# A change to a kernel

A Trainium2 kernel in raw Bass. Each change is traced through the code before it is run; then its result is given, and at the end why.

## The inputs

From the reference program:

~~~python
D_MODEL = 1024
BATCH = 1
SEQ = 512
DEPTH = 1
POOL_WINDOWS = (2, 4, 8, 16)
POOL_GROUPS = len(POOL_WINDOWS)
POOL_GROUP_DIM = D_MODEL // 16
POOL_WIDTH = POOL_GROUPS * POOL_GROUP_DIM
ATTN_PATTERNS = ((128, 1), (512, 4), (2048, 16))
N_ATTN_GROUPS = len(ATTN_PATTERNS)
HEAD_DIM = 64
HEADS_PER_GROUP = 4
N_ATTN_HEADS = N_ATTN_GROUPS * HEADS_PER_GROUP
ATTN_WIDTH = N_ATTN_HEADS * HEAD_DIM
ATTN_OUT_WIDTH = HEADS_PER_GROUP * HEAD_DIM
ROPE_THETA = 10000.0
BLOCK = 128
N_BRANCHES = 2
IN_WIDTH = POOL_WIDTH + 3 * ATTN_WIDTH + N_BRANCHES * D_MODEL
D_FF = ((8 * D_MODEL // 3 + 255) // 256) * 256
N_MOD = 9
EPS = 1e-6
DEPTH_2 = 2
N_MIXERS = 2
N_CONV_LAYERS = (DEPTH_2 + N_MIXERS - 1) // N_MIXERS
N_ATTN_LAYERS = DEPTH_2 // N_MIXERS
CONV_WIDTH = 3
N_HEADS = 16
KV_LATENT = 128
N_IDX_HEADS = 8
IDX_DIM = 64
TOPK_MAX = 256
Q_BLOCK = 128
ATTN_IN_WIDTH = N_HEADS * KV_LATENT + KV_LATENT + N_IDX_HEADS * IDX_DIM + IDX_DIM + N_IDX_HEADS
N_BUCKETS = 32
def setup_inputs(seed=0):
    out = dict(first_inputs(seed))
    for name, value in second_inputs(seed + 1).items():
        if name != "x":
            out[name + "_2"] = value
    return out
def setup_inputs(seed=0):
    import zlib
    import numpy as np
    out = dict(_drawn_inputs(seed))
    spreads = {}
    factors = {'g_norm_ffn1': 4.297,
     'g_norm_mix': 4.205,
     'pool_scale': 2.729,
     'g_norm_ffn2': 4.483,
     'kv_norm_g_2': 8.0,
     'kidx_ln_g_2': 8.0,
     'kidx_ln_b_2': 8.0,
     'router_bg_2': 6.78,
     'router_be_2': 8.0}
    for name, (base, spread) in spreads.items():
        noise = np.random.default_rng([zlib.crc32(name.encode()), seed]).standard_normal(out[name].shape)
        drawn = base * np.exp(spread * noise) if base else spread * noise
        out[name] = __import__('jax').numpy.asarray(drawn.astype(out[name].dtype))
    for name, factor in factors.items():
        out[name] = (out[name] * factor).astype(out[name].dtype)
    return out
~~~

## The kernel

This version passes the check below. Parts that the changes do not touch are left out, as marked.

~~~python
from contextlib import ExitStack
import numpy as np
import concourse.bass as bass
from concourse import mybir
F32 = mybir.dt.float32
I32 = mybir.dt.int32
U32 = mybir.dt.uint32
F32R = mybir.dt.float32r
ALU = mybir.AluOpType
ACT = mybir.ActivationFunctionType
AXX = mybir.AxisListType.X
P = 128
SEQ = 512
D = 1024
KT = D // P
# ... lines 16 to 29 left out
IDX_DIM = 64
# ... lines 31 to 39 left out
WIN = 64
SLOTS = PAIRS + WIN
MAX_ROUNDS = SEQ // WIN
# ... lines 43 to 59 left out
for _name, _n in (("ident", P), ("causal", P), ("before", P), ("slot", PAIRS), ("lane", 2 * WIN), ("invf", 1), ("lanecol", 1),
# ... lines 61 to 65 left out
def constants():
# ... lines 67 to 75 left out
    put("lane", np.broadcast_to(np.arange(2 * WIN) % WIN, (P, 2 * WIN)))
# ... lines 77 to 96 left out
    put("lanecol", p % WIN)
# ... lines 98 to 105 left out
        self.eng, self.sem, self.n = eng, sem, 0
# ... lines 107 to 111 left out
def build(nc, A, out):
    with ExitStack() as ctx:
# ... lines 114 to 116 left out
        def sem(name):
            if name not in _sems:
                _sems[name] = ctx.enter_context(nc.semaphore(name))
            return _sems[name]
# ... lines 121 to 138 left out
        ones = sb("ones", [P, P])
# ... lines 140 to 146 left out
        gpart = sb("gpart", [P, 4, KT])
# ... lines 148 to 151 left out
        bank = [ctx.enter_context(nc.psum_tensor(f"bank{i}", [P, 512], F32)) for i in range(8)]
        ident = keep[:, CC["ident"]:CC["ident"] + P]
        causal = keep[:, CC["causal"]:CC["causal"] + P]
        before = keep[:, CC["before"]:CC["before"] + P]
# ... lines 156 to 158 left out
        lane = keep[:, CC["lane"]:CC["lane"] + 2 * WIN]
# ... lines 160 to 211 left out
        TB = area(26624, 3, SEQ)
# ... lines 213 to 232 left out
        XW = area(21504, 2, KT, WIN)
        SA = area(22528, 2, 2 * WIN)
        HB = area(22784, 2, 2 * WIN)
        HM = area(23040, 2, 2 * WIN)
# ... lines 237 to 304 left out
        def ada_chunks(n):
            for _ in range(n):
# ... lines 307 to 310 left out
        def steps_before(a):
            return ADA_STEPS * (a // 2) if isinstance(a, int) and a < ADA_FIRST else a * ADA_STEPS - ADA_STEPS * (ADA_FIRST // 2)
# ... lines 313 to 400 left out
        def high(i):
            which, n = splits[i]
            _, nk, cols, _, _ = streams[which][n]
# ... lines 404 to 438 left out
        def chunk(which, n):
            _, nk, cols, _, _ = streams[which][n]
# ... lines 441 to 443 left out
        ATT = dict(mm=16, s=16, max=16, e=16, ri=16, p=16, tp=8, pt=8, pv=16, y=8)
# ... lines 445 to 450 left out
        def _(sp):
            def load(which, n):
                src, nk, cols, _, _ = streams[which][n]
                slot = slots[which][n]
                sp.dma_start(wview(slot, nk, cols), src).then_inc(sem(f"w_{slot}"), 16)
            def matrix(layer, j, e, q, s):
                w = ("exp_w1", "exp_w3", "exp_w2")[j]
                one = A[w][layer, e:e + 1] if isinstance(e, int) else A[w][layer, bass.ds(e, 1)]
                slot = 3 * (s % 2) + j
                nk, cols = (KT, D_EXP) if j < 2 else (2, D)
                sp.wait_ge(sem(f"moe{layer}_{('ab', 'ab', 'y')[j]}"), q * 2 + (s - 1))
                rows = one.rearrange("a (p k) n -> p (a k) n", p=P)
                sp.dma_start(wview(slot, nk, cols), rows).then_inc(sem(f"w_m{layer}{slot}"), 16)
            def experts(layer, e, q):
                for s in (1, 2):
                    matrix(layer, 0, e + s, q, s)
                    matrix(layer, 1, e + s, q, s)
                    matrix(layer, 2, e + (s - 1), q, s - 1)
# ... lines 469 to 476 left out
            for layer in range(2):
                used = last_use["ab"[layer]]
                for slot in (0, 1, 3, 4, 2, 5):
# ... lines 480 to 484 left out
                    one = A[w][layer, slot // 3]
                    rows = one.rearrange("(p k) n -> p k n", p=P)
                    sp.dma_start(wview(slot, nk, cols), rows).then_inc(sem(f"w_m{layer}{slot}"), 16)
                sp.wait_ge(sem("moe_plan"), layer + 1)
                rounds = sp.value_load(plan[0:1, 0:1], min_val=1, max_val=MAX_ROUNDS)
                half = EXPERTS // 2
                for j in range(3):
                    matrix(layer, j, 2, 1, 0)
                for j, e, q, s in ((0, 3, 1, 1), (1, 3, 1, 1), (2, 3, 1, 1), (0, 4, 1, 2), (1, 4, 1, 2)):
                    matrix(layer, j, e, q, s)
                with sp.Fori(0, rounds) as j:
                    with sp.Fori(2, half - 1) as i:
                        experts(layer, i * 2, j * half + i)
                    for m, s in ((0, 1), (1, 1), (2, 0), (2, 1)):
                        matrix(layer, m, EXPERTS - 2 + s, j * half + (half - 1), s)
                    with sp.If(j + 1 < rounds):
                        for m in range(2):
                            matrix(layer, m, 0, j * half + half, 0)
                        experts(layer, 0, j * half + half)
                        experts(layer, 2, j * half + (half + 1))
                if layer == 0:
# ... lines 506 to 519 left out
        def _(pool):
            st = Steps(pool, sem("pool_step"))
            st.did(pool.memset(ones[:], 1.0))
# ... lines 523 to 540 left out
            pool.dma_start(gpart[:], lnrows[0:4].rearrange("v (p k) -> p v k", p=P)).then_inc(sem("ln_vectors"), 16)
# ... lines 542 to 565 left out
            st.did(pool.tensor_tensor(PD[0:64, 0], PS2[0:64, 0, N], PRC[0:64, 0], ALU.mult))
            st.wait()
            st.did(pool.tensor_tensor(PD[64:P, 0], PS4[64:P, 0, N], PRC[64:P, 0], ALU.mult))
            st.wait()
            st.did(pool.tensor_tensor(PS2[:, 1, N], PS4[:, 1, N], PS4[:, 1, 12:524], ALU.add))
            st.wait()
            st.did(pool.tensor_tensor(PD[0:64, 1], PS2[0:64, 1, N], PRC[0:64, 1], ALU.mult))
            st.wait()
            st.did(pool.tensor_tensor(PS4[64:P, 1, N], PS2[64:P, 1, N], PS2[64:P, 1, 8:520], ALU.add))
            st.wait()
            st.did(pool.tensor_tensor(PD[64:P, 1], PS4[64:P, 1, N], PRC[64:P, 1], ALU.mult))
            st.wait()
            pool.tensor_tensor(PD, PD, PB[:, :, N], ALU.subtract).then_inc(sem("pool_d"), 1)
            for layer in range(2):
                xw, a_b = sem(f"moe{layer}_xw"), sem(f"moe{layer}_ab")
                for t in range(2):
                    pool.wait_ge(sem("xt"), 4 * layer + t + 1)
                    pool.tensor_tensor(grouped(XTL, t), byrow(t), grouped(XTH, t).bitcast(F32), ALU.subtract)\
                        .then_inc(sem("xt_low"), 1)
                pool.wait_ge(sem("moe_tail"), layer + 1)
                pool.wait_ge(sem("moe_plan"), layer + 1)
                n = pool.value_load(plan[0:1, 1:2], min_val=EXPERTS // 2, max_val=MAX_ROUNDS * EXPERTS // 2)
# ... lines 588 to 597 stand in the diff
                pool.wait_ge(sem("moe_swtp"), 8 * layer + 8)
                for v, row in enumerate((layer, 2 + layer) + ((5, 7) if layer else ())):
                    pool.dma_start(ROWS[:, v], lnrows[row].partition_broadcast(P)).then_inc(sem("ln_vectors"), 16)
                with pool.Fori(2, n) as i:
                    for s in range(2):
                        pool.wait_ge(a_b, i * 2 + (s - 1))
                        window(i * 2 + s, s)
                pool.wait_ge(sem("ln_vectors"), 160 if layer else 64)
                for t in range(TT):
                    st.did(pool.tensor_tensor(HT[:, t], HT[:, t], ROWS[:, 0], ALU.mult))
                for t in range(TT):
                    if t == 0:
                        st.wait()
                    pool.tensor_tensor(HT[:, t], HT[:, t], ROWS[:, 1], ALU.add).then_inc(sem("resid"), 1)
                if layer == 0:
                    pool.wait_ge(sem("ht"), 16)
                    pool.dma_start(ROW2, lnrows[4].partition_broadcast(P)).then_inc(sem("ln_vectors"), 16)
                    pool.dma_start(BKT[0:BUCKETS], A["consts"][0:BUCKETS, CC["bucket"]:CC["bucket"] + 640])\
                        .then_inc(sem("bias_dma"), 16)
                    pool.dma_start(RB[0:BUCKETS], A["rel_bias"]).then_inc(sem("bias_dma"), 16)
                    pool.wait_ge(sem("vb"), 2)
# ... lines 619 to 634 left out
        def _(act):
            st = Steps(act, sem("act_step"))
            A_ = nc.scalar.activation
            act.dma_start(par[:], A["params"]).then_inc(sem("par"), 16)
            act.dma_start(keep[:], A["consts"][:, 0:N_KEEP]).then_inc(sem("keep"), 16)
            def evac(dst, src, s):
                A_(dst, src, ACT.Copy).then_inc(sem(s), 1)
            act.wait_ge(sem("par"), 16)
            A_(csil[:], par[:, PC["c"]:PC["c"] + KT], ACT.Silu).then_inc(sem("csil"), 1)
            act.wait_ge(sem("x_in"), 16)
            for t in range(TT):
                st.did(A_(U[:, 2 * t:2 * t + 2], xtok[:, t].rearrange("p (a b) -> p a b", a=2), ACT.Square,
# ... lines 647 to 649 left out
            A_(small[:, 56:57], epsc[:, 0:1], ACT.Sqrt)
            A_(small[:, 48:52], small[:, 60:64], ACT.Sqrt, scale=1.0 / D, bias=epsc[:, 0:1]).then_inc(sem("root"), 1)
            for k in range(KT):
                act.wait_ge(sem("x_tp"), k + 1)
                evac(H[:, k], bank[k % 4][:], "x_h")
            def weights_high(i, j=None, more=0):
# ... lines 656 to 661 left out
                A_(buf, ring[:, slots[which][n], 0:nk * cols], ACT.Copy).then_inc(sem("w_high"), 1)
            def tile_high(dst, src):
                A_(dst, src, ACT.Copy).then_inc(sem("t_high"), 1)
# ... lines 665 to 683 left out
            def squares(i, tiles):
                for k in tiles:
                    act.wait_ge(sem("h"), 8 * (i - 1) + k + 1)
                    A_(U[:, k], H[:, k], ACT.Square).then_inc(sem("squares"), 1)
            def norm(i, shift, split=False):
                if i == 0:
                    weights_high(0)
                else:
                    A_(small[:, 56:57], epsc[:, 0:1], ACT.Sqrt)
                    squares(i, range(4, KT))
                    act.wait_ge(sem("sumsq"), i)
                    A_(small[:, 48:52], bank[0][:, 0:4], ACT.Sqrt, scale=1.0 / D, bias=epsc[:, 0:1])\
# ... lines 696 to 698 left out
                for k in range(KT):
                    act.wait_ge(sem("normed"), 8 * i + k + 1)
                    if split:
                        A_(UP[0][:, k], U[:, k], ACT.Identity, bias=shift(k)).then_inc(sem("t_high"), 1)
# ... lines 703 to 705 left out
                    A_(U[:, k], U[:, k], ACT.Identity, bias=shift(k)).then_inc(sem("u"), 1)
# ... lines 707 to 712 left out
            def ffn(i):
                a, silu, base, s0 = sem("ffn_a"), sem("ffn_silu"), FT * i, split_at[f"ffn{i}"]
                def tile(j, r):
                    act.wait_ge(a, j + (base + 1))
                    dst = G[:, j] if isinstance(j, int) else G[:, bass.ds(j, 1)].rearrange("p a s -> p (a s)")
                    A_(dst, bank[2 * (r % 2)][:], ACT.Silu).then_inc(silu, 1)
# ... lines 719 to 737 left out
            def deviation(j, t):
                act.wait_ge(sem("mv"), 4 * j + t + 1)
                A_(SD[:, t:t + 1], MV[:, t, 1:2], ACT.Sqrt, bias=epsc[:, 1:2]).then_inc(sem("sd"), 1)
            def lifted(j, t):
                act.wait_ge(sem("lt"), 8 * j + 2 * t + 1)
                for k in range(4):
                    x = A_(U[:, k, P * t:P * t + P], turned_banks(j, t)[0][:, P * k:P * k + P], ACT.Identity,
                           scale=ln_col(j, "g", k), bias=ln_col(j, "b", k))
# ... lines 746 to 749 left out
            def layer_norm(j):
                A_(small[:, 56:57], epsc[:, 1:2], ACT.Sqrt)
# ... lines 752 to 756 left out
                    if j in (0, 2):
                        rounded_tokens(j, t - 1)
                if j < 3:
                    lifted(j, 3)
                if j in (0, 2):
                    rounded_tokens(j, 3)
            def moe(l):
                A_(BEFORE, before, ACT.Copy).then_inc(sem("moe_ge"), 1)
                A_(ONES, ones[:], ACT.Copy).then_inc(sem("moe_ge"), 1)
                act.wait_ge(sem("moe_m"), 2 * l + 1)
                for t in range(TT):
                    A_(RK[:, 96 + 8 * t:104 + 8 * t], LG[:, t, 0:GROUPS], ACT.Exp, bias=RK[:, 64 + t:65 + t],
                       accum_out=RK[:, 68 + t:69 + t]).then_inc(sem("moe_ge"), 1)
                act.wait_ge(sem("moe_m"), 2 * l + 2)
                A_(RK[:, 76:80], RK[:, 72:76], ACT.Exp).then_inc(sem("moe_ge"), 1)
                act.wait_ge(sem("ln_vectors"), 32)
                def gate_part(e, s):
                    act.wait_ge(sem(f"moe{l}_ab"), e + 1)
                    A_(SA[:, s], bank[s][:, 0:P], ACT.Silu).then_inc(sem(f"moe{l}_silu"), 1)
                def turned(e, s):
                    act.wait_ge(sem(f"moe{l}_tp"), e + 1)
                    evac(HM[:, s], bank[2 + s][:, 0:P], f"moe{l}_ht")
# ... lines 779 to 795 stand in the diff
                turned(1, 1)
                act.wait_ge(sem("moe_wrow"), l + 1)
                for c in range(2):
                    evac(WROW[0:2, c], bank[6 + c][0:2, :], "moe_wrow_out")
                gate_part(2, 0)
                with act.Fori(2, n) as i:
                    turned(i * 2 - 2, 0)
                    gate_part(i * 2 - 1, 1)
                    turned(i * 2 - 1, 1)
                    gate_part(i * 2, 0)
                but_last, last = ends(act)
                turned(but_last, 0)
                gate_part(last, 1)
                turned(last, 1)
                act.wait_ge(sem("moe_wslot"), l + 1)
                for g in range(16):
                    act.wait_ge(sem("moe_ystp"), 16 * l + g + 1)
                    half, s = g // 8, g % 8
                    A_(YSH[half][:, s], bank[g % 4][:], ACT.Copy, scale=WSLOT[:, 16 + s:17 + s]).then_inc(sem("moe_ysh"), 1)
            norm(0, lambda k: mod[:, k:k + 1], True)
            act.wait_ge(sem("side_tp"), 1)
            evac(LROW[0:64], bank[7][0:64, 0:P], "side_out")
# ... lines 818 to 820 left out
            A_(sinT, TB[:, 0], ACT.Sin).then_inc(sem("tables"), 1)
            A_(cosT, TB[:, 1], ACT.Sin).then_inc(sem("tables"), 1)
# ... lines 823 to 841 left out
            for k in range(2):
                act.wait_ge(sem("yp_mm"), k + 1)
                A_(YP[:, k], bank[6 + k][:], ACT.Copy, scale=col("pool_scale", k)).then_inc(sem("yp"), 1)
            def branch_gate(g):
                act.wait_ge(sem("mix_tile"), MIX + g + 1)
                A_(GT[:, g], bank[7][:], ACT.Sigmoid).then_inc(sem("mix_evac"), 1)
            def exponential(p):
                for s in range(2):
                    u = 2 * p + s
                    act.wait_ge(sem("att_max"), u + 1)
                    A_(S1[:, u % 4], S1[:, u % 4], ACT.Exp, bias=small[:, u:u + 1],
                       accum_out=small[:, 16 + u:17 + u]).then_inc(sem("att_e"), 1)
            def scaled(p):
                for s in range(2):
                    u = 2 * p + s
                    act.wait_ge(sem("att_ri"), u + 1)
                    A_(S1[:, u % 4], S1[:, u % 4], ACT.Copy, scale=small[:, 32 + u:33 + u]).then_inc(sem("att_p"), 1)
            def turned(p):
                act.wait_ge(sem("att_tp"), p + 1)
                act.wait_ge(sem("att_pv"), 2 * p)
                for s in range(2):
                    st.did(A_(PT1[:, s, 0:512], bank[4 + s][:], ACT.Copy))
                A_(PT1[:, :, 512:768], bank[6][:].rearrange("p (s n) -> p s n", s=2), ACT.Copy).then_inc(sem("att_pt"), 1)
# ... lines 865 to 867 left out
            for p in range(1, 8):
# ... lines 869 to 871 left out
                turned(p - 1)
# ... lines 873 to 875 left out
            turned(7)
# ... lines 877 to 906 left out
            moe(0)
# ... lines 908 to 916 left out
            A_(DS[:, 216:224], DS[:, 192:200], ACT.Sqrt).then_inc(sem("sdev"), 1)
            def query(h):
                act.wait_ge(sem("dsa_q"), h + 1)
                A_(Q2[:, h], query_bank(h)[:], ACT.Copy, scale=-LATENT ** -0.5).then_inc(sem("q2"), 1)
# ... lines 921 to 927 left out
            for qb in range(1, TT):
                for h in range(IDX_HEADS):
# ... lines 930 to 932 left out
                    A_(IR[:, m % 2, 0:(qb + 1) * P], bank[m % 4][:, 0:(qb + 1) * P], ACT.Relu,
                       scale=IDX_DIM ** -0.5).then_inc(sem("idx_relu"), 1)
# ... lines 935 to 940 left out
            for i in range(len(units) + 3):
                if i < len(units):
                    n = (units[i][0] + 1) * P
                    act.wait_ge(sem("att_max"), ATT["max"] + i + 1)
                    A_(S2[:, i % 4, 0:n], S2[:, i % 4, 0:n], ACT.Exp, scale=-1.0, bias=DS[:, i:i + 1],
                       accum_out=DS[:, 64 + i:65 + i]).then_inc(sem("att_e"), 1)
                if 0 <= i - 1 < len(units):
# ... lines 948 to 950 left out
                    A_(S2[:, u % 4, 0:n], S2[:, u % 4, 0:n], ACT.Copy, scale=DS[:, 128 + u:129 + u])\
                        .then_inc(sem("att_p"), 1)
                if i >= 3:
                    u = i - 3
                    n = (units[u][0] + 1) * P
                    if u % 2 == 0:
# ... lines 957 to 959 left out
                        A_(probs(u), bank[2][:, 0:n].rearrange("p (j q) -> p j q", q=P), ACT.Copy)\
# ... lines 961 to 967 left out
            moe(1)
            layer_norm(3)
        @block.vector
        def _(dve):
# ... lines 972 to 978 left out
            def ada(n, a, r, more=0, buf=AC):
                landed(dve, "a", n, more)
                if not isinstance(a, int) or a >= ADA_FIRST:
# ... lines 982 to 996 left out
            def ada_mod(a, r, at=4):
                dve.wait_ge(sem("ada_mm"), a + 1)
                if isinstance(a, int):
# ... lines 1000 to 1071 left out
            def ffn(i):
                b, g, silu, base, s0 = sem("ffn_b"), sem("ffn_g"), sem("ffn_silu"), FT * i, split_at[f"ffn{i}"]
                def tile(j, r):
                    dve.wait_ge(silu, j + (base + 1))
                    dve.wait_ge(b, j + (base + 1))
                    dst = G[:, j] if isinstance(j, int) else G[:, bass.ds(j, 1)].rearrange("p a s -> p (a s)")
# ... lines 1078 to 1163 left out
            def angles():
                dve.wait_ge(sem("rows"), 16 * 12)
                ang, k1, turn = TB[:, 0], TB[:, 1], TB[:, 2]
# ... lines 1167 to 1178 left out
                seq(TSc(turn, k1, float(np.pi), float(-2 * np.pi), ALU.is_gt, ALU.mult))
                seq(TTn(k1, k1, turn, ALU.add))
# ... lines 1181 to 1324 left out
            def moe(l):
# ... lines 1326 to 1394 left out
                for j in range(MAX_ROUNDS):
                    st.did(TSc(REM[:, 64 * j:64 * j + 64], cnt, lanecol, float(WIN * j), ALU.subtract, ALU.is_gt))
                    st.did(TSc(STI[:, 64 * j:64 * j + 64], startf, float(WIN * j), float(PAIRS), ALU.add, ALU.min))
                seq(nc.vector.tensor_reduce(first_of[:, 0:1], cnt, AXX, ALU.max))
                seq(TSc(plan[:, 2:3], first_of[:, 0:1], float(WIN - 1), None, ALU.add))
# ... lines 1400 to 1412 left out
                for j, w in enumerate((w0, w1)):
                    TTn(WH[:, TT * j:TT * j + TT, 1], w, WH[:, TT * j:TT * j + TT, 0].bitcast(F32), ALU.subtract)\
                        .then_inc(sem("moe_wsplit"), 1)
                dve.wait_ge(sem("moe_plan"), l + 1)
                n = dve.value_load(plan[0:1, 1:2], min_val=EXPERTS // 2, max_val=MAX_ROUNDS * EXPERTS // 2)
                def hidden(e, s):
                    dve.wait_ge(sem(f"moe{l}_silu"), e + 1)
                    m = REM[:, e:e + 1] if isinstance(e, int) else REM[:, bass.ds(e, 1)]
                    STT(out=HB[:, s], in0=SA[:, s], scalar=m, in1=bank[s][:, P:2 * P],
                        op0=ALU.mult, op1=ALU.mult).then_inc(sem(f"moe{l}_h"), 1)
                def collect(e, s):
                    at = dve.value_load(STI[0:1, e:e + 1] if isinstance(e, int) else STI[0:1, bass.ds(e, 1)],
                                        min_val=0, max_val=PAIRS)
                    dve.wait_ge(sem(f"moe{l}_y"), e + 1)
                    dve.wait_ge(sem(f"moe{l}_add"), e + 1)
                    w = YST[:, :, bass.ds(at, WIN)]
                    TTn(w, bank[4 + s][:].rearrange("p (k n) -> p k n", k=KT), w, ALU.add)\
                        .then_inc(sem(f"moe{l}_add"), 1)
                hidden(0, 0)
                dve.wait_ge(sem("moe_gather"), 16 * l + 16)
# ... lines 1433 to 1436 left out
                nc.vector.memset(YFLAT[:, 4096:KT * SLOTS], 0.0).then_inc(sem(f"moe{l}_add"), 1)
# ... lines 1438 to 1472 left out
            moe(0)
# ... lines 1474 to 1556 left out
            for i in range(len(units) + 8):
                if i < len(units):
# ... lines 1559 to 1561 left out
                    dve.wait_ge(sem("att_mm"), ATT["mm"] + i + 1)
# ... lines 1563 to 1571 left out
                    u = i - 3
                    n = (units[u][0] + 1) * P
                    dve.wait_ge(sem("att_tp"), ATT["tp"] + u + 1)
                    if u >= 8:
                        dve.wait_ge(sem("att_pv"), ATT["pv"] + u // 4 - 1)
                    nc.vector.tensor_copy(probs(u), bank[3][:, 0:n].rearrange("p (j q) -> p j q", q=P))\
                        .then_inc(sem("turned_odd"), 1)
                for g in given_at(i - 1):
                    qb, h = units[4 * g]
                    dve.wait_ge(sem("att_pv"), ATT["pv"] + g + 1)
                    nc.vector.tensor_copy(Q2[:, h:h + 4, qb * P:qb * P + P],
                                          bank[4 + g % 2][:].rearrange("p (h q) -> p h q", h=4)).then_inc(sem("att_y"), 1)
                    if g == 14:
                        for k in range(4):
                            tile_low(tiles_at["dsa_out"] + k, UP, out_slot("dsa_out", 0) + k, Q2[:, k])
                if i == 3 * HEADS2 + 2:
                    weights_low(split_at["dsa_out"])
            dve.wait_ge(sem("resid"), 8)
            out_low("dsa_out", HEADS2, lambda k: Q2[:, k], UP, lambda: deep_out("dsa_out", 4, 2, 0), half_at=6)
            layer_norm(2, lambda t: deep_out("dsa_out", 4, 2, 1, (t,)))
            moe(1)
        @block.tensor
# ... lines 1594 to 1599 stand in the diff
                for j in range(2):
                    x = mm(bank[at + r % 2][:, P * j:P * j + P], buf[:, r % 2, 0, P * j:P * j + P],
                           ones[:], start=True, stop=True)
                x.then_inc(sem("ada_mm"), 1)
            def ada_columns(a):
                landed(pe, "a", a)
                w = chunk("a", a)
                for j in range(2):
                    for k in range(KT):
                        x = mm(bank[4][:, 2 * a + j:2 * a + j + 1], w[:, k, P * j:P * j + P], csil[:, k:k + 1],
                               start=(k == 0), stop=(k == KT - 1))
                x.then_inc(sem("ada_mm"), 1)
            def ada_sum(a):
                pe.wait_ge(sem("ada_step"), steps_before(a) + ADA_STEPS)
                for j in range(2):
                    x = mm(bank[4][:, 2 * a + j:2 * a + j + 1], AC[:, (a // 2) % 2, 0, P * j:P * j + P], ones[:, 0:1],
                           start=True, stop=True)
                x.then_inc(sem("ada_mm"), 1)
            def sums(i, k, first_, ready, n):
                pe.wait_ge(sem(ready), n)
                for t in range(TT):
                    x = mm(bank[0][:, t:t + 1], U[:, k, P * t:P * t + P], ones[:, 0:1],
# ... lines 1622 to 1624 left out
            def rstd(i):
                for t in range(TT):
                    pe.wait_ge(sem("diag"), TT * i + t + 1)
                    x = mm(bank[6][:, P * t:P * t + P], ones[:], diag[:, t], start=True, stop=True)
                x.then_inc(sem("rstd"), 1)
            def norm(i):
                for k in range(5, KT):
                    sums(i, k, k == 0, "squares", 8 * (i - 1) + k + 1)
                rstd(i)
            pe.wait_ge(sem("csil"), 1)
            for a in range(0, ADA_FIRST, 2):
                ada_columns(a + 1)
                ada_sum(a)
                if a == 0:
                    pe.wait_ge(sem("x_in"), 16)
                    pe.wait_ge(sem("keep"), 16)
                    for k in range(KT):
                        if k >= 4:
                            pe.wait_ge(sem("x_h"), k - 3)
                        for t in range(TT):
                            i = tp(bank[k % 4][:, P * t:P * t + P], xtok[:, t, P * k:P * k + P], ident)
                        i.then_inc(sem("x_tp"), 1)
# ... lines 1647 to 1652 stand in the diff
                           start=first_ and n == 0, stop=last_ and n == 2)
                return i
            def ffn(i):
                a, b, g, base, s0 = sem("ffn_a"), sem("ffn_b"), sem("ffn_g"), FT * i, split_at[f"ffn{i}"]
                def pair(c, r, it):
                    for s in range(2):
                        if it is not None or r > 0:
                            pe.wait_ge(g, c * 2 + (base + s - 1))
                        if it is None and r == s == 0:
                            for k in range(KT):
                                pe.wait_ge(sem("t_low"), tiles_at[f"ffn{i}"] + k + 1)
                                for which, sm in enumerate((a, b)):
                                    if k == 0:
                                        pe.wait_ge(sem("w_low"), s0 + which + 1)
                                    x = passes(bank[which][:], both(s0 + which), (k, slice(0, P)),
                                               (UP[0][:, k], UP[1][:, k]), k == 0, k == KT - 1)
                                    if k == KT - 1:
                                        x.then_inc(sm, 1)
                        for which, sm in enumerate((a, b)) if it is not None or r + s else ():
                            if s == 0:
                                pe.wait_ge(sem("w_low"), c * 2 + (s0 + which + 1))
# ... lines 1674 to 1721 left out
            def token_output(name, kts, x, turn, logits):
                i, tl, n = split_at[name], tiles_at[name], kts // 4
                def product(half, c, k, t):
# ... lines 1725 to 1727 left out
                    for m, (a, b) in enumerate(((x[0], w[0]), (x[0], w[1]), (x[1], w[0]))):
                        last = mm(bank[4 * half + t][:], a[:, at, P * t:P * t + P], b[:, k - 4 * c, :],
# ... lines 1730 to 1740 left out
                for t in range(TT):
# ... lines 1742 to 1750 left out
                    if t >= 1:
                        turn(t - 1)
# ... lines 1753 to 1755 left out
                turn(3)
# ... lines 1757 to 1766 left out
            def logits_of(l, t):
                pe.wait_ge(sem("u_low"), 8 * l + t + 1)
                pe.wait_ge(sem("u_high"), 8 * l + t + 1)
                for k in range(KT):
                    x = mm(bank[0][:, 72 * t:72 * t + 72], U[:, k, P * t:P * t + P], rw[:, l, k],
# ... lines 1772 to 1775 left out
            def rot(r):
# ... lines 1777 to 1782 left out
                mm(bank[4 + r % 2][:], rotm, src, start=True, stop=True).then_inc(sem("rot"), 1)
            landed(pe, "a", mix_at[7])
            w = chunk("a", mix_at[7])
            for k in range(KT):
                pe.wait_ge(sem("u"), k + 1)
                for t in range(TT):
                    x = mm(bank[t][:, 0:256], U[:, k, P * t:P * t + P], w[:, k, :], start=(k == 0), stop=(k == KT - 1))
# ... lines 1790 to 1793 left out
            for m in range(4, MIX):
# ... lines 1795 to 1803 left out
                else:
# ... lines 1805 to 1807 left out
                    for k in range(KT):
                        w = [v[:, at:at + 2, 256 * k:256 * k + 256] for v, at in ((WHM, 1), (ring_low, lo))]
                        for n, (a, b) in enumerate(((UM[0], w[0]), (UM[0], w[1]), (UM[1], w[0]))):
                            x = mm(bank[m % 4][:].rearrange("p (g n) -> p g n", g=2), a[:, k, t:SEQ:CLASSES], b,
# ... lines 1812 to 1819 left out
            for k in range(2):
                mm(bank[6 + k][:], wpool[:, k], PD[:, k], start=True, stop=True).then_inc(sem("yp_mm"), 1)
            def scores(p):
                hp, c = p // CLASSES, p % CLASSES
                pe.wait_ge(sem("att_s"), 2 * p)
                for g in range(3):
                    for s in range(2):
# ... lines 1827 to 1829 left out
                        x = mm(dst, Q[R, 2 * g + hp, c:SEQ:CLASSES], keys, start=True, stop=True)
# ... lines 1831 to 1840 left out
            def turned(p):
                pe.wait_ge(sem("att_p"), 2 * p + 2)
                pe.wait_ge(sem("att_y"), p)
                for s in range(2):
                    for j in range(6):
                        dst = bank[4 + s][:, P * j:P * j + P] if j < 4 else bank[6][:, P * (2 * s + j - 4):P * (2 * s + j - 3)]
                        x = tp(dst, S1[:, 2 * (p % 2) + s, P * j:P * j + P], ident)
                x.then_inc(sem("att_tp"), 1)
            def values(p):
                hp, c = p // CLASSES, p % CLASSES
                pe.wait_ge(sem("att_pt"), p + 1)
                for j in range(6):
                    v = V[:, 0, j] if j < 4 else V[:, j - 3, c]
                    for s in range(2):
                        h = 2 * hp + s
                        x = mm(bank[4][64 * s:64 * s + 64, 0:P], v[:, 64 * h:64 * h + 64], PT1[:, s, P * j:P * j + P],
# ... lines 1857 to 1864 left out
            for p in range(1, 8):
                scores(p)
                branch_gate(2 * p - 1)
                turned(p - 1)
                branch_gate(2 * p)
                values(p - 1)
            turned(7)
# ... lines 1872 to 1877 left out
            for d in range(KT):
# ... lines 1879 to 1882 left out
                for b, y in enumerate((YP, YA)):
                    for k in range(2):
                        x = mm(bank[4 + (2 * d + b) % 4][:], chunk("a", n + b)[:, k, P * d:P * d + P], y[:, k],
# ... lines 1886 to 1904 left out
                    if d == 0:
                        pe.wait_ge(sem("w_low"), split_at["conv"] + 2)
                        for k in range(KT):
                            pe.wait_ge(sem("t_low"), tiles_at["conv"] + k + 1)
                            for which in range(2):
                                x = passes(bank[which][:], both(split_at["conv"] + which), (k, slice(0, P)),
                                           (UP[0][:, k], UP[1][:, k]), k == 0, k == KT - 1)
                                if k == KT - 1:
                                    x.then_inc(sem(names[which]), 1)
                    for which in range(3) if d else (2,):
                        n = split_at["conv"] + 3 * j + which
                        pe.wait_ge(sem("w_low"), n + 1)
                        w = both(n)
                        for k in range(KT):
                            x = passes(bank[3 * s + which][:], w, (k, slice(P * s, P * s + P)),
                                       (UP[0][:, k], UP[1][:, k]), k == 0, k == KT - 1)
                        x.then_inc(sem(names[which]), 1)
                    residual(d)
            pe.wait_ge(sem("conv_bc"), 8)
            pe.wait_ge(sem("side_out"), 9)
            pe.wait_ge(sem("rows"), 16 * 12)
# ... lines 1926 to 1931 stand in the diff
                for shift in range(1, TT + 1):
                    n = min(TT - 1, TT + 1 - shift)
# ... lines 1934 to 1939 stand in the diff
                               start=(t == j == 0), stop=(t == TT - 1 and j == 1))
                    if t == TT - 1:
                        x.then_inc(sem("moe_gather"), 1)
                for t in range(TT):
                    pe.wait_ge(sem("moe_sel"), 8 * l + t + 1)
                    pe.wait_ge(sem("xt_low"), 4 * l + t + 1)
                    for k in range(KT):
                        gather(0, k, t)
                def up(e, landed16, s):
                    pe.wait_ge(sem(f"moe{l}_xw"), e + 1)
                    for which in range(2):
                        pe.wait_ge(sem(f"w_m{l}{3 * s + which}"), landed16)
                    for k in range(KT):
                        for f in range(2):
                            c0 = D_EXP * k + f
                            x = mm(bank[s][64 * f:64 * f + 64, 0:2 * P].rearrange("p (w n) -> p w n", w=2),
                                   XW[:, s, k], ring[:, 3 * s:3 * s + 2, c0:c0 + 2 * P - 1:2],
                                   start=(k == 0), stop=(k == KT - 1))
                    x.then_inc(sem(f"moe{l}_ab"), 1)
                def turn(e, s):
                    pe.wait_ge(sem(f"moe{l}_h"), e + 1)
                    tp(bank[2 + s][:, 0:P], HB[:, s], ident).then_inc(sem(f"moe{l}_tp"), 1)
                def down(e, landed16, s):
                    pe.wait_ge(sem(f"moe{l}_ht"), e + 1)
                    if not isinstance(e, int) or e > 1:
                        pe.wait_ge(sem(f"moe{l}_add"), e)
                    pe.wait_ge(sem(f"w_m{l}{3 * s + 2}"), landed16)
                    w = wview(3 * s + 2, 2, D)
                    for d in range(KT):
                        for f in range(2):
                            for r in (0, 64):
                                x = mm(bank[4 + s][r:r + 64, WIN * d:WIN * d + WIN],
                                       w[:, f, P * d + r:P * d + r + 64], HM[:, s, WIN * f:WIN * f + WIN],
                                       start=(f == 0), stop=(f == 1))
                    x.then_inc(sem(f"moe{l}_y"), 1)
                def weight_row(c):
                    for t in range(TT):
                        for j, picked in enumerate((FIRST, SEL)):
# ... lines 1978 to 1998 stand in the diff
                up(2, 32, 0)
                pe.wait_ge(sem("moe_wrow_out"), 2 * l + 2)
                for s in range(8):
                    x = tp(bank[6][:, 2 * s:2 * s + 2], WROW[0:2, s // 4, P * (s % 4):P * (s % 4) + P], ident[0:2, 0:2])
                x.then_inc(sem("moe_wcol"), 1)
                for g in range(8):
                    if g >= 3:
                        pe.wait_ge(sem("moe_swt"), 8 * l + g - 2)
                    for t in range(TT):
                        x = tp(bank[(1, 3, 7)[g % 3]][:, P * t:P * t + P], SEL32[:, t, P * g:P * g + P], ident)
                    x.then_inc(sem("moe_swtp"), 1)
                pe.wait_ge(sem("moe_swt"), 8 * l + 8)
                with pe.Fori(2, n) as i:
                    turn(i * 2 - 2, 0)
                    up(i * 2 - 1, i * 16, 1)
                    down(i * 2 - 2, i * 16, 0)
                    turn(i * 2 - 1, 1)
                    up(i * 2, i * 16 + 16, 0)
                    down(i * 2 - 1, i * 16, 1)
                but_last, last = ends(pe)
                turn(but_last, 0)
                up(last, n * 16, 1)
                down(but_last, n * 16, 0)
                turn(last, 1)
                down(last, n * 16, 1)
                pe.wait_ge(sem(f"moe{l}_add"), n * 2 + 1)
# ... lines 2025 to 2031 left out
                def tokens_back(half, t):
                    if half:
                        pe.wait_ge(sem("ht"), 8 * (1 + 2 * l) + t + 1)
                    for s in range(8):
                        for j, part in enumerate((YSH, YSL)):
                            x = mm(bank[4 + t][:], SWT[s][:, P * t:P * t + P], part[half][:, s],
# ... lines 2038 to 2054 left out
            moe(0)
# ... lines 2056 to 2058 left out
            mm(bank[6][0:HEADS2, :], RB[0:BUCKETS], BKT[0:BUCKETS, 0:512], start=True, stop=True)
            mm(bank[7][0:HEADS2, 0:P], RB[0:BUCKETS], BKT[0:BUCKETS, 512:640], start=True, stop=True)\
                .then_inc(sem("vb_mm"), 1)
            def qi(b, w, c0):
                for k in range(KT):
                    x = mm(bank[b][:], w[:, k, c0:c0 + P], U[:, k], start=(k == 0), stop=(k == KT - 1))
# ... lines 2065 to 2067 left out
            for t in range(TT):
                for k in range(KT):
                    x = mm(bank[4][:, P * t:P * t + P], U[:, k, P * t:P * t + P], w[:, k, 0:P],
# ... lines 2071 to 2079 left out
            for t in range(TT):
                for k in range(KT):
                    x = mm(bank[5][:, 72 * t:72 * t + 72], U[:, k, P * t:P * t + P], w[:, k, P:200],
# ... lines 2083 to 2088 left out
            for j in range(2):
                for k in range(KT):
                    pe.wait_ge(sem("t_high"), tiles_at["dsa_q"] + k + 1)
                    for n in range(2):
                        mm(query_bank(j)[:], w[n][:, k, P * j:P * j + P], UQ[0][:, k], start=(k == n == 0), stop=False)
            for j in range(2):
                for k in range(KT):
                    pe.wait_ge(sem("t_low"), tiles_at["dsa_q"] + k + 1)
                    x = mm(query_bank(j)[:], w[0][:, k, P * j:P * j + P], UQ[1][:, k], start=False, stop=(k == KT - 1))
# ... lines 2098 to 2110 left out
            for qb in range(1, TT):
                for h in range(IDX_HEADS):
# ... lines 2113 to 2118 left out
                    mm(bank[m % 4][:, 0:n], QI[R, h // 2, P * qb:P * qb + P], KIT[R, 0:n], start=True, stop=True)\
# ... lines 2120 to 2131 left out
            def logits(u):
# ... lines 2133 to 2136 left out
                mm(bank[u % 2][:, 0:n], Q2[:, h, qb * P:qb * P + P], CKVT[:, 0:n], start=True, stop=False)
                mm(bank[u % 2][:, 0:n], IDENT[:, 0], MASK[:, qb - 1, 0:n] if qb else CAUSAL[:, 0], start=False, stop=True)\
# ... lines 2139 to 2142 left out
            def turned(u):
                if u % 2:
                    pe.wait_ge(sem("turned_odd"), u // 2 + 1)
                else:
                    pe.wait_ge(sem("att_pt"), ATT["pt"] + u // 2 + 1)
            for i in range(len(units) + 7):
                if i < len(units):
                    logits(i)
                if 0 <= i - 3 < len(units):
                    u = i - 3
                    pe.wait_ge(sem("att_p"), ATT["p"] + u + 1)
                    if u >= 2:
                        turned(u - 2)
                    for j in range(units[u][0] + 1):
                        x = tp(bank[2 + u % 2][:, P * j:P * j + P], S2[:, u % 4, P * j:P * j + P], ident)
                    x.then_inc(sem("att_tp"), 1)
                g, j = (i - 7) // 4, (i - 7) % 4
                if i >= 7 and g < 16 and j <= units[4 * g][0]:
                    qb = units[4 * g][0]
                    if j == 0:
                        turned(4 * g + 2)
                        turned(4 * g + 3)
                        if g >= 2:
                            pe.wait_ge(sem("att_y"), ATT["y"] + g - 1)
# ... lines 2167 to 2172 stand in the diff
_WEIGHTS = ["x", "positions", "w_ada", "w_ffn1_in", "w_ffn1_out", "w_in", "w_pool", "w_pool_branch",
            "w_attn_branch", "w_out", "w_ffn2_in", "w_ffn2_out"]
_WEIGHTS2 = ["conv_w_in", "conv_w_out", "attn_w_in", "kv_norm_g", "kidx_ln_g", "kidx_ln_b", "attn_w_out",
             "rel_bias", "router_wg", "router_bg", "router_we", "router_be", "exp_w1", "exp_w3", "exp_w2"]
_SQUEEZE = {"w_ada", "w_ffn1_in", "w_ffn1_out", "w_in", "w_pool", "w_pool_branch", "w_attn_branch", "w_out",
            "w_ffn2_in", "w_ffn2_out", "conv_w_in", "conv_w_out", "attn_w_in", "attn_w_out"}
def kernel(**inputs):
    import numpy as _np
    import concourse.bacc as _bacc
    from concourse import mybir as _mybir
    from concourse.bass_utils import run_bass_kernel_spmd as _run
    nc = _bacc.Bacc("TRN2", target_bir_lowering=False, num_devices=1)
    arrays, A = {}, {}
    def give(name, a):
        a = _np.ascontiguousarray(a)
        arrays[f"in_{name}"] = a
        A[name] = nc.dram_tensor(f"in_{name}", a.shape, _mybir.dt.from_np(a.dtype), kind="ExternalInput").ap()
    for name in _WEIGHTS + _WEIGHTS2:
        a = _np.asarray(inputs[name if name in _WEIGHTS else name + "_2"])
        give(name, a[0] if name in _SQUEEZE else a)
    parts = []
# ... lines 2194 to 2202 left out
~~~

## The check

Each version is built for the chip and then run in the instruction-level simulator with its race detector on. The run must end, and the outputs must be finite and agree with the reference within bounds. A version can fail by a data race, a semaphore race, a deadlock, NaN or inf, wrong values, a read of memory that it has not written, or a refusal by the build. The simulator fills memory that was never written with NaN and refuses most reads of bytes that still belong to an earlier tile.

## Change 1, to the kernel above

~~~diff
--- before.py
+++ after.py
@@ -588,10 +588,11 @@
                 def window(e, s):
                     at = pool.value_load(STI[0:1, bass.ds(e, 1)] if not isinstance(e, int) else STI[0:1, e:e + 1],
                                          min_val=0, max_val=PAIRS)
-                    if isinstance(e, int) and e == 1:
-                        pool.wait_ge(sem("moe_xst"), 16 * layer + 16)
+                    if isinstance(e, int) and e < 2:
+                        pool.wait_ge(sem("moe_xst"), 16 * layer + (16 if e else 8))
                     pool.tensor_copy(XW[:, s], XST[:, :, bass.ds(at, WIN)]).then_inc(xw, 1)
-                window(1, 1)
+                for s in range(2):
+                    window(s, s)
                 for s in range(2):
                     pool.wait_ge(a_b, s + 1)
                     window(2 + s, s)
@@ -779,17 +780,12 @@
                 for g in range(16):
                     act.wait_ge(sem("moe_gather"), 16 * l + g + 1)
                     c, k = g // 8, g % 8
-                    if g == 1:
-                        for d in range(KT):
-                            act.wait_ge(sem("moe_gather"), 16 * l + d + 1)
-                            x = A_(XW[:, 0, d], bank[d][:, 0:WIN], ACT.Identity, scale=gpart[:, l, d:d + 1],
-                                   bias=gpart[:, 2 + l, d:d + 1])
-                        x.then_inc(sem(f"moe{l}_xw"), 1)
                     A_(XST[:, k, 512 * c:512 * c + 512], bank[gathered_in(c, k)][:], ACT.Identity,
                        scale=gpart[:, l, k:k + 1], bias=gpart[:, 2 + l, k:k + 1]).then_inc(sem("moe_xst"), 1)
-                    if g == 6:
+                    if g == 8 + 2:
                         gate_part(0, 0)
-                turned(0, 0)
+                    if g == 8 + 4:
+                        turned(0, 0)
                 act.wait_ge(sem("moe_plan"), l + 1)
                 n = act.value_load(plan[0:1, 1:2], min_val=EXPERTS // 2, max_val=MAX_ROUNDS * EXPERTS // 2)
                 gate_part(1, 1)
@@ -1594,6 +1590,9 @@
         def _(pe):
             mm, tp = nc.tensor.matmul, nc.tensor.transpose
             pe.wait_ge(sem("pool_step"), 1)
+            def unused(n, b):
+                for _ in range(n):
+                    mm(bank[b][:, 0:P], ones[:], ones[:], start=True, stop=True)
             def ada(a, r, at=4, buf=AC):
                 pe.wait_ge(sem("ada_step"), steps_before(a) + ADA_STEPS)
                 pe.wait_ge(sem("ada_mod"), a - 1)
@@ -1647,6 +1646,7 @@
                 if a == 4:
                     rstd(0)
                     tp(bank[7][0:64, 0:P], par[:, PC["ln1_g"]:PC["ln1_g"] + 64], ident).then_inc(sem("side_tp"), 1)
+            unused(16, 5)
             def passes(o, w, cols, x, first_, last_):
                 for n, (a, b) in enumerate(((w[0], x[0]), (w[0], x[1]), (w[1], x[0]))):
                     i = mm(o, a[:, cols[0], cols[1]], b,
@@ -1926,6 +1926,7 @@
             token_output("conv_out", KT, UP, lambda t: turn_tokens(0, t), lambda t: logits_of(0, t))
             def moe(l):
                 pe.wait_ge(sem("moe_ge"), 7 * l + 2)
+                unused(40, 7)
                 pe.wait_ge(sem("moe_ea"), l + 1)
                 mm(bank[5][:, 0:256], BEFORE, EA.rearrange("p t n -> p (t n)"), start=True, stop=False)
                 mm(bank[5][:, 256:320], ONES, EA[:, 3], start=False, stop=False)
@@ -1934,6 +1935,7 @@
                     x = mm(bank[5][:, 64 * shift:64 * (shift + n)], ONES, EA[:, 0:n].rearrange("p t n -> p (t n)"),
                            start=False, stop=(shift == TT))
                 x.then_inc(sem("moe_rank"), 1)
+                unused(16, 7)
                 def gather(c, k, t):
                     for j, part in enumerate((XTH, XTL)):
                         x = mm(bank[gathered_in(c, k)][:], part[:, t, P * k:P * k + P], SEL[:, t, 512 * c:512 * c + 512],
@@ -1978,21 +1980,24 @@
                             x = mm(bank[6 + c][0:2, :], WH[:, TT * j + t], picked[:, t, 512 * c:512 * c + 512],
                                    start=(t == j == 0), stop=(t == TT - 1 and j == 1))
                     return x
-                pe.wait_ge(sem("moe_xst"), 16 * l + 1)
-                up(0, 16, 0)
                 pe.wait_ge(sem("moe_sel"), 8 * l + 8)
                 for k in range(KT):
                     pe.wait_ge(sem("moe_xst"), 16 * l + (gathered_in(1, k) + 1 if k < 5 else k + 4))
                     for t in range(TT):
                         gather(1, k, t)
-                turn(0, 0)
-                down(0, 16, 0)
+                    if k == 2:
+                        up(0, 16, 0)
+                    if k == 4:
+                        turn(0, 0)
+                    if k == 5:
+                        down(0, 16, 0)
+                pe.wait_ge(sem("moe_wsplit"), 2 * l + 2)
+                pe.wait_ge(sem("moe_xst"), 16 * l + 13)
+                weight_row(0)
                 pe.wait_ge(sem("moe_plan"), l + 1)
                 n = pe.value_load(plan[0:1, 1:2], min_val=EXPERTS // 2, max_val=MAX_ROUNDS * EXPERTS // 2)
                 pe.wait_ge(sem("moe_xst"), 16 * l + 16)
                 up(1, 16, 1)
-                pe.wait_ge(sem("moe_wsplit"), 2 * l + 2)
-                weight_row(0)
                 weight_row(1).then_inc(sem("moe_wrow"), 1)
                 turn(1, 1)
                 down(1, 16, 1)
@@ -2167,6 +2172,7 @@
                     x = mm(bank[4 + g % 2][:], CKV[:, j], PT4[:, g % 2, j], start=(j == 0), stop=(j == qb))
                     if j == qb:
                         x.then_inc(sem("att_pv"), 1)
+            unused(30, 6)
             pe.wait_ge(sem("att_y"), ATT["y"] + 16)
             token_output("dsa_out", HEADS2, UP, lambda t: turn_tokens(2, t), lambda t: logits_of(1, t))
             moe(1)
~~~

### Trace

1. The diff, hunk by hunk.
 a. Pool `window`: e = 0 now waits `moe_xst` 16l+8, e = 1 waits 16l+16; `window(0,0)` is added before `window(1,1)`. It touches XW[:,0], XST, STI and `moe{l}_xw`.
 b. ACT: the block that filled XW[:,0] from the banks at g == 1 is removed. `gate_part(0,0)` moves from g = 6 to g = 10, and `turned(0,0)` moves from after the loop to g = 12.
 c. PE: helper `unused(n, b)` runs n matmuls of ones × ones into bank b, columns 0:128.
 d. `unused(16,5)` after the ada loop.
 e. `unused(40,7)` after the `moe_ge` wait, and `unused(16,7)` after the rank.
 f. PE moe: `up(0)`, `turn(0)`, `down(0)` move in between the gathers of c = 1; `weight_row(0)` moves ahead of the plan load, behind `moe_wsplit` and `moe_xst` 16l+13.
 g. `unused(30,6)` after the second attention.

2. Hunk a, data. Does XW[:,0] receive complete data? ACT runs g = 0..15 with c = g//8, so `moe_xst` 16l+8 means all eight k of columns 0:512. Expert 0's start should be slot 0 (STI is `startf + 64j`, and nothing precedes expert 0), so the window is columns 0:64, inside that half. ACT meanwhile writes columns 512:1024 of XST, which are disjoint. `window(1,1)` keeps 16l+16 and may reach into the second half. XW[:,0] then holds what ACT formerly computed with the same scale and bias.

3. Hunk a, counter. `moe{l}_xw` formerly got +1 from ACT and the rest from Pool; now all come from Pool in order: value 1 after e = 0, 2 after e = 1. `up(0)` waits 1, `up(1)` waits 2. `window(2,0)` still waits a_b ≥ 1, so XW[:,0] is not overwritten before `up(0)` has read it. One incrementer, monotone: no semaphore race.

4. Removed waits in hunks b and f: the ACT block waited `moe_gather` up to 16l+8, and PE waited `moe_xst` 16l+1 for bank 0. On PE, `up(0)` now waits `xw` ≥ 1, which follows Pool's 16l+8, so every c = 0 bank (`bank[d]` for k = d) has been evacuated. Bank 0 is free for `up(0)`, and so are banks 2 and 4, unless a c = 1 gather uses them.

5. Does a c = 1 gather use bank 0, 2 or 4? `gathered_in` is left out. The passing order put `up(0)` in bank 0 before these gathers, with its readers running beside them, so bank 0 is not among them. `turn(0)` wrote bank 2 with only `moe_h` waited, so bank 2 is excluded too. Bank 4 was protected by `turned(0,0)` after g = 15, so that line alone does not exclude it. The thresholds help: k < 5 waits `gathered_in + 1`, while k = 5, 6, 7 wait 9, 10, 11, the evacuations of c = 1, k = 0, 1, 2. Five fresh banks and then reuse of three fits {1,3,5,6,7}, the eight without 0, 2, 4. No printed line gives a conflict.

6. `weight_row(0)` writes bank 6 after `moe_xst` 16l+13, so g = 8..12, the five fresh banks, have been evacuated. The reused banks (k = 5, 6, 7) are those of k = 0, 1, 2. Under the natural order 1,3,5,6,7 these are 1, 3, 5, and bank 6 is k = 3, evacuated at count 12. The threshold 13 covers it. Bank 7 (`weight_row(1)`) still follows 16l+16. WH is covered by `moe_wsplit` 2l+2, SEL by `moe_sel` 8l+8. The writer of FIRST is left out; if it is an earlier DVE instruction, strict FIFO on that engine puts it before the split increments.

7. Deadlock by hand, l = 0. PE: gather(1,0..2), `up(0)`, gather 3, gather 4, `turn(0)`, gather 5, `down(0)`, gathers 6, 7. ACT: g = 0..7, giving count 8; Pool copies, `xw` = 1. ACT g = 8, 9, 10 need `moe_gather` 9, 10, 11, which are gathers 0..2, issued before `up(0)`. Then `gate_part(0,0)` waits ab ≥ 1: `up(0)` needs no later ACT step. g = 11, 12 need gathers 3, 4, which precede `turn(0)`. `turned(0,0)` waits tp ≥ 1; `turn(0)` waits h ≥ 1 from DVE `hidden(0,0)`, which waits silu ≥ 1, already given. `down(0)` waits ht ≥ 1, given at g = 12; gather 5 waits only 9. g = 13 needs gather 5, before `down(0)`. Gathers 6, 7 wait 10, 11. Then g = 14, 15 run to count 16, and `window(1,1)`, `up(1)` follow. `weight_row(0)` needs 13, reached after gather 4. No cycle here.

8. Does Pool's path to `window(0,0)` need something later? Pool waits `moe_tail` and `moe_plan` first. DVE prints its `moe_plan` wait before `hidden(0,0)`, so the plan does not depend on `up(0)`. The incrementer of `moe_tail` is left out. If it came after DVE's `hidden(0,0)` it would close a cycle through `up(0)`; no printed line places it there. This stays an open risk.

9. For l = 1 the thresholds are 24, 32, 29 and `moe_gather` 17..32, on the same pattern; the per-layer `moe1_*` semaphores start at zero.

10. Hunk c: `ones` is written by Pool, and PE waits `pool_step` 1 first. Output 128 fp32 columns is 512 bytes, within one bank; F32 operands match the existing `rstd` use.

11. `unused(16,5)`: the printed earlier PE writes use banks 0..4, 6, 7; no printed reader of bank 5 precedes it.

12. `unused(40,7)` now writes before the `moe_ea` wait. Could DVE or ACT still read bank 7? `token_output` wrote it (half 1, t = 3), and its result feeds layer norm t = 3. `logits_of(l, t)` waits both `u_low` and `u_high` at 8l+t+1, so for t = 3 the turned tiles have been consumed; `moe_ge` also follows ACT's `layer_norm`. The next writers, the gathers, are on PE, where matmuls complete in order, and start a fresh group. `unused(16,7)` has the same neighbours.

13. `unused(30,6)`: the attention loop uses banks 0..5. Earlier bank 6 held the bias product in `vb_mm`, whose `vb` count Pool waits on; other bank 6 readers there are left out, but `token_output` overwrites that bank next on PE anyway. No group is open in bank 6.

14. Weighing. No certain fault appears. The riskiest new access is Pool's early XW[:,0] copy, whose data is closed by `moe_xst` 16l+8 and whose consumer is closed by `xw`. The remaining risks are the unseen place of `moe_tail` (deadlock) and the unseen bank map (data race). The forecast is a pass.

Verdict before the run: it passes the check (chance of passing: 72 in 100).

### Result

The version passed the check.

## Why change 1 passed

A near version failed with a data race:

~~~text
PsumBankConflict: PSUM bank conflict (core 0): PE WRITE(bank0) and the earlier Activation READ(bank0) both use PSUM bank 0, partitions 0-31, and nothing orders them: the earlier instruction is Activation instruction #14 and engine PE is only synchronized with Activation instructions through #13.
Prior Instruction I-1134 : ACT Activation wait:S[x_tp]>=5 out=[dt.float32@H_set+2048:[[4096, 128], [1, 512]]] in=[dt.float32@bank0_set:[[512, 128], [1, 512]], 0, 1, 0] func=ActivationFunctionType.Copy  update:S[x_h]++1
[cut]
~~~

From that version to this one:

~~~diff
--- before.py
+++ after.py
@@ -1647,5 +1647,5 @@
                     rstd(0)
                     tp(bank[7][0:64, 0:P], par[:, PC["ln1_g"]:PC["ln1_g"] + 64], ident).then_inc(sem("side_tp"), 1)
-            unused(28, 0)
+            unused(16, 5)
             def passes(o, w, cols, x, first_, last_):
                 for n, (a, b) in enumerate(((w[0], x[0]), (w[0], x[1]), (w[1], x[0]))):
~~~

The easiest place to break is the filler after the ada loop. In that loop PE transposes x into `bank[k % 4]`, and ACT empties each with `evac(H[:, k], bank[k % 4][:], "x_h")`. PE waits `x_h` only to `k - 3`, so to 4 at k = 7. That wait does not order the evacuations of k = 4..7, from banks 0..3, before later PE writes.

The near version issued `unused(28, 0)` there. Its message names a PE write to bank 0 against the ACT read that waits `x_tp` >= 5, which is k = 4, the fifth evacuation, with PE synchronized only through the instruction before it. The rule, two engines on one bank and quadrant need an order, comes from the message and agrees with the Trainium skill on bank collisions.

`unused(16, 5)` names a bank that no printed earlier line reads: x uses banks 0..3, `ada_columns` and `ada_sum` bank 4, `rstd` bank 6, `side_tp` bank 7.

Without the filler, the printed `ffn` writes bank 0 behind `t_low`, likely what protected it there. The moved expert-0 work holds by `moe_xst` 16l+8 before Pool's copy and `xw` >= 1 before `up(0)`.

The trace in hindsight. The forecast was right. Step 11 decided the place the near run exposes, though step 14 ranked the early XW[:,0] copy as riskiest and never noted that the evacuations of banks 0..3 were still open. Step 6 rested on "Under the natural order", a guess about the left-out `gathered_in`; step 5 on the same map; step 2 on a guess that slot 0 starts expert 0, which the removed `bank[d][:, 0:WIN]` supports. Step 13's "overwrites that bank next on PE anyway" closes nothing, because the `att_y` wait stands between the filler and that write. The pass settles, in the simulator, the `moe_tail` deadlock doubt of step 8 and the bank-map doubt. A chip run: not run.

To carry over. When a change adds PE matmuls into a PSUM bank ahead of existing waits, count which evacuations of that bank PE has already waited for; a wait lagging by four tiles leaves the last four unordered.
